# A change to a kernel

A Trainium2 kernel in raw Bass. Each change is traced through the code before it is run; then its result is given, and at the end why.

## The inputs

From the reference program:

~~~python
D_MODEL = 1024
BATCH = 1
SEQ = 256
DEPTH = 2
N_MEM = 256
EPS = 1e-6
A_WIDTH = 512
CONV_WIDTH = 3
POOL_WINDOWS = (2, 4, 8, 16)
POOL_GROUP = 128
B_WIDTH = 512
C_HEADS = 8
C_LATENT = 128
C_HEAD_DIM = 64
IDX_HEADS = 8
IDX_DIM = 64
DSA_TOPK_MAX = 256
Q_BLOCK = 128
REL_BUCKETS = 32
REL_MAX_DIST = 128
D_HEADS = 4
D_KEY = 128
D_VAL = 128
CHUNK = 64
X_HEADS = 4
X_HEAD_DIM = 256
N_KEYS = 128
N_EXPERTS = 16384
PEER_HEADS = 8
PEER_QDIM = 256
PEER_HALF = 128
PEER_TOPK = 16
PEER_BLOCK = 128
EVEN_SPLITS = (512, 512, 512, 512)
ODD_SPLITS = (1024, 128, 512, 64, 8, 512, 512, 512, 512)
EVEN_IN = 2048
ODD_IN = 3784
MIX_WIDTH = 1024
BLOCK = 128
MLA_HEADS = 8
MLA_Q_LORA = 256
MLA_KV_LORA = 128
MLA_NOPE = 64
MLA_ROPE = 32
MLA_V = 64
ROPE_BASE = 10000.0
DIL_HEADS = 8
DIL_HEAD_DIM = 64
DIL_PATTERNS = ((128, 1), (512, 4), (2048, 16))
SWA_Q_HEADS = 16
SWA_KV_HEADS = 2
SWA_HEAD_DIM = 64
SWA_WINDOW = 128
D_FF = -(-8 * D_MODEL // (3 * 256)) * 256
N_ODD = DEPTH // 2
def setup_inputs(seed=0):
    out = dict(first_inputs(seed))
    for name, value in second_inputs(seed + 1).items():
        if name != "x":
            out[name + "_2"] = value
    return out
def setup_inputs(seed=0):
    import zlib
    import numpy as np
    out = dict(_drawn_inputs(seed))
    spreads = {}
    factors = {'even_pool_scale': 2.901,
     'odd_kv_norm': 8.0,
     'odd_hg_norm': 6.684,
     'mem_norm': 5.988,
     'xattn_norm': 7.456,
     'peer_norm': 4.487,
     'e_q_norm_2': 7.498,
     'e_kv_norm_2': 4.002,
     'ffn_norm_2': 2.745,
     'o_sinks_2': 3.558}
    for name, (base, spread) in spreads.items():
        noise = np.random.default_rng([zlib.crc32(name.encode()), seed]).standard_normal(out[name].shape)
        drawn = base * np.exp(spread * noise) if base else spread * noise
        out[name] = __import__('jax').numpy.asarray(drawn.astype(out[name].dtype))
    for name, factor in factors.items():
        out[name] = (out[name] * factor).astype(out[name].dtype)
    return out
~~~

## The kernel

This version passes the check below. Parts that the changes do not touch are left out, as marked.

~~~python
from contextlib import ExitStack
import concourse.bass as bass
from concourse import mybir
import numpy as np
P = 128
T = 256
NT = T // P
D = 1024
DC = D // P
EPS = 1e-6
BLK = 1024
SLOTS = 2
# ... lines 13 to 18 left out
NEG = -1.0e30
# ... lines 20 to 23 left out
D_FF = 2816
# ... lines 25 to 43 left out
NORMS = [("mix0", DC, "mix_norm", 0), ("mem", DC, "mem_norm", 0), ("x0", DC, "xattn_norm", 0),
# ... lines 45 to 48 left out
NORM_NO = {n[0]: i for i, n in enumerate(NORMS)}
# ... lines 50 to 53 left out
def attention_items(kind):
    heads = {"x0": 4, "x1": 4, "dsa": 8, "mla": 16, "swa": 16}[kind]
# ... lines 56 to 64 left out
def plan_groups():
# ... lines 66 to 87 left out
    def keys_values(l):
# ... lines 89 to 92 left out
        for hh in range(2):
            for tt in range(NT):
                g((x + "v", hh, tt), "act")
            for kp in range(4):
                blocks.append(((x + "v", hh, kp), ("rows", x + "v", hh, kp) if kp < 3 else (x + "v", hh, NT - 1)))
# ... lines 98 to 194 left out
    for m in range(13):
        g(("mla_in", m), "act")
        blocks.append((("mla_in", m, 0), ("mla_in", m)))
# ... lines 198 to 203 left out
    for kp in range(4):
        blocks.append((("vb", kp), ("rows", "vb", kp) if kp < 3 else ("vb", NT - 1)))
# ... lines 206 to 216 left out
    att("mla", "dve")
# ... lines 218 to 231 left out
    lin("swa_in", 9, "act")
# ... lines 233 to 235 left out
    att("swa", "dve")
# ... lines 237 to 242 left out
def build_stacks(nc, x, mem, vecs, cst, w_stream, iw_w, sinks, rel_bias, c_cnt, c_neg, c_masks, c_bucket,
                 c_rope, c_dil, c_swa, out):
    groups, blocks = plan_groups()
    NO = {key: n for n, (key, _) in enumerate(groups)}
    BNO = {key: n for n, (key, _) in enumerate(blocks)}
    reader = ["dve" if r == "both" else r for _, r in groups]
# ... lines 249 to 254 left out
    bank_of, before, holder, turn = [], [], {}, 0
    for n, (key, _) in enumerate(groups):
# ... lines 257 to 263 left out
    with ExitStack() as ctx:
        def sb(name, shape, dt=F32):
            return ctx.enter_context(nc.sbuf_tensor(name, shape, dt))
        def sem(name):
            return ctx.enter_context(nc.semaphore(name))
        def stage(*wanted):
            with ExitStack() as scope:
                held = [scope.enter_context(nc.sbuf_tensor(name, [P] + list(shape), dt)) for name, shape, dt in wanted]
                return [t[tuple([slice(None)] * (len(w[1]) + 1))] for t, w in zip(held, wanted)]
        AR = 32768 - DC * T
        h = stage(("h_before", [AR], F32), ("h", [DC, T], F32))[1]
        (gates,) = stage(("gates", [N_KEYS, T], F32))
        h_back, sums = stage(("h_back", [DC, T], F32), ("sums", [NT, D], F32))
        MEM0, ATT0 = AR - 2 * DC * T, AR - 2 * DC * T - 9344
        _, memH, memL = stage(("mem_before", [MEM0], F32), ("memH", [DC, T], F32R), ("memL", [DC, T], F32R))
        _, att_L, att_P, att_PT, att_O, att_OTH, att_OTL = stage(
# ... lines 280 to 282 left out
        ev_pv, ev_u, ev_c, ev_b, ev_cu, ev_z, ev_s0, ev_s1, ev_s2, ev_s3, ev_pool, ev_cnt, ycat, poolH, poolL, \
            ycatH, ycatL, mem_raw = stage(
# ... lines 285 to 291 left out
        _, rel_bucket, rel_rows = stage(("rel_before", [MEM0 - 1024], F32), ("rel_bucket", [512], F32),
                                        ("rel_rows", [512], F32))
        x_k, x_v, x_q = stage(("x_k", [8, 256], F32), ("x_v", [2, 1024], F32), ("x_q", [8, 256], F32))
        pr_qH, pr_qL, pr_s, pr_w, pr_v, pr_i, pr_if, pr_c, pr_cw, pr_eq, pr_m, x1_k, x1_v = stage(
            ("pr_qH", [16, 256], F32R), ("pr_qL", [16, 256], F32R), ("pr_s", [2, 16, 128], F32),
            ("pr_w", [16, 128], F32), ("pr_v", [2, 16, 16], F32), ("pr_i", [2, 16, 16], F32),
            ("pr_if", [2, 16, 16], F32), ("pr_c", [8, 256], F32), ("pr_cw", [8, 256], F32), ("pr_eq", [2048], F32),
            ("pr_m", [14, 8, 16], F32), ("x1_k", [2, 256], F32), ("x1_v", [2, 512], F32))
        pr_tv, pr_px, pr_pa, pr_pb, pr_paf, pr_pbf = [pr_m[:, k] for k in range(6)]
        pr_e, pr_g, pr_i1, pr_i2 = [[pr_m[:, 6 + 2 * k], pr_m[:, 7 + 2 * k]] for k in range(4)]
        od_q, od_ckv, od_ik, od_iq, od_hq, od_hf, od_hg, od_hi, od_ckvn, od_ckvT, od_iw, od_sel, od_relb, \
            od_yH, od_yL, od_neg, od_rel, od_sc, hg_A, hg_f, hg_QL0, hg_QL1, hg_KL0, hg_KL1, hg_dq, hg_dk, \
            hg_dq1, hg_dk1, hg_mask, hg_S, hg_X = stage(
                ("od_q", [8, 256], F32), ("od_ckv", [256], F32), ("od_ik", [256], F32), ("od_iq", [4, 256], F32),
                ("od_hq", [4, 256], F32), ("od_hf", [4, 256], F32), ("od_hg", [4, 256], F32),
                ("od_hi", [2, 512], F32), ("od_ckvn", [256], F32), ("od_ckvT", [2, 128], F32),
                ("od_iw", [2, 8], F32), ("od_sel", [2, 256], F32),
                ("od_relb", [16, 256], F32), ("od_yH", [8, 256], F32R), ("od_yL", [8, 256], F32R),
                ("od_neg", [2, 256], F32), ("od_rel", [2, 256], F32), ("od_sc", [2, 256], F32),
                ("hg_A", [1024], F32), ("hg_f", [1024], F32), ("hg_QL0", [1024], F32), ("hg_QL1", [1024], F32),
                ("hg_KL0", [1024], F32), ("hg_KL1", [1024], F32), ("hg_dq", [512], F32), ("hg_dk", [512], F32),
                ("hg_dq1", [512], F32), ("hg_dk1", [512], F32),
                ("hg_mask", [8, 128], F32), ("hg_S", [8, 128], F32), ("hg_X", [4, 128], F32))
        hg_QL, hg_KL, hg_k = [hg_QL0, hg_QL1], [hg_KL0, hg_KL1], od_hf
        hg_dqs, hg_dks = [hg_dq, hg_dq1], [hg_dk, hg_dk1]
        hg_o = hg_A.rearrange("p (a b) -> p a b", a=4)
# ... lines 318 to 329 stand in the diff
        sb("arena", [P, 32768])
        (sq,) = stage(("sq", [DC, T], F32))
        (onehot,) = stage(("onehot", [16, P], F32))
        act_in, wgtH, wgtL = stage(("act_in", [4, T], F32), ("wgtH", [2, T], F32R), ("wgtL", [2, T], F32R))
        sb("shared", [P, DC * T])
        hnH, hnL = sb("hnH", [P, DC, T], F32R), sb("hnL", [P, DC, T], F32R)
        ring = sb("ring", [P, SLOTS, 2 * BLK])
        wH, wL = sb("wH", [P, NBUF, BLK], F32R), sb("wL", [P, NBUF, BLK], F32R)
        act_out = sb("act_out", [P, 2, T])
        root_sb = act_out[:, 0, :]
        vec = sb("vec", [P, NVEC])
        con = sb("con", [P, NCST])
        iww = sb("iww", [P, DC, 8])
        snk = sb("snk", [P, 16])
        rb = sb("rb", [32, 8])
        slotT = sb("slotT", [P, 3, T])
        small = sb("small", [P, 96])
        eps = small[:, 80:81]
# ... lines 348 to 366 left out
        group_done = sem("group_done")
        read_by = {"act": sem("read_by_act"), "dve": sem("read_by_dve")}
        bank_high = sem("bank_high")
        slot_in = [sem(f"slot_in{i}") for i in range(SLOTS)]
        w_high, w_low = sem("w_high"), sem("w_low")
        v_done = sem("v_done")
        values, highs = sem("values"), sem("highs")
        sq_done, hn_done, gathered = sem("sq_done"), sem("hn_done"), sem("squares_gathered")
        chain_v, chain_a = sem("chain_v"), sem("chain_a")
        x_in, mem_in, con_in, cst_in, cnt_in, odd_in_s, rb_in, ml_in, sw_in = [
            sem(n) for n in ("x_in", "mem_in", "tables_in", "small_weights_in", "cnt_in", "odd_consts_in", "relb_in", "mla_consts_in",
                             "swa_bias_in")]
        h_parked, h_back_in, kv_back_in = [sem(n) for n in ("h_parked", "h_back_in", "x1_kv_back_in")]
        kv_parked = [sem(f"x1_kv_parked{i}") for i in range(2)]
        zero_done, ev_y, pooled = sem("zero_done"), sem("ev_y"), sem("pooled")
        att_logits, att_probs = sem("att_logits"), sem("att_probs")
        tops, exps, picks = sem("tops"), sem("exps"), sem("picks")
        onehots, weighted, wgt_high, wgt_low = [sem(n) for n in ("onehots", "weighted", "wgt_high", "wgt_low")]
        u_done, u_read, g_done, g_read = [sem(n) for n in ("u_done", "u_read", "g_done", "g_read")]
        act_parked = [sem(f"act_parked{i}") for i in range(2)]
        act_back = [sem(f"act_back{i}") for i in range(4)]
        act_sums, dve_sums = sem("act_sums"), sem("dve_sums")
        bucket_in, table_out, rows_out = [sem(n) for n in ("bucket_in", "rel_table_out", "relb_rows_out")]
        lb_max, lb_exp = sem("lb_max"), sem("lb_exp")
        hg_sig, hg_ln, hg_diff, hg_exp, hg_prod = [sem(n) for n in ("hg_sig", "hg_ln", "hg_diff", "hg_exp", "hg_prod")]
# ... lines 392 to 397 stand in the diff
        def relevance(tt, hd):
            if tt:
                return (hg_QL1, hg_KL1)[hd // 4][:, hd % 4 * T:(hd % 4 + 1) * T]
            return od_rel[:, hd % 2, 0:P]
        def freed_by(b):
            return blocks[b][1]
        def last_read(b):
            key = freed_by(b)
            if key[0] == "rows":
                return NO[(*key[1:-1], 0)] - 0.5
            if key[0] == "act":
                return len(groups)
            if key[0] == "ffd":
                return NO[(f"ffn{key[1]}d", key[2])] - 0.5
            return NO[(f"peer{key[1]}slotT", NT - 1)] if key[0] == "peer" else NO[key]
        def split_high(eng, b, i=0):
            eng.wait_ge(slot_in[b // 2 % SLOTS], i * 16 + 16 * (b // 4 + 1))
            if b >= NBUF:
# ... lines 416 to 420 left out
                elif key[0] == "rows":
# ... lines 422 to 426 left out
            eng.activation(wH[:, b % NBUF, :], raw(b), ACT.Copy).then_inc(w_high, 1)
# ... lines 428 to 446 left out
        def read_of(eng, key):
            n = NO[key]
            feed(eng, n)
            eng.wait_ge(read_by[reader[n]], rank[n])
# ... lines 451 to 455 left out
        for kind in ("x0", "dsa", "x1", "mla", "swa"):
# ... lines 457 to 462 left out
        ATT_SCALE = {"x0": 1.0, "x1": 1.0, "dsa": 128 ** -0.5, "swa": 64 ** -0.5}
        def att_scale(kind, hd):
            if kind == "mla":
                return 96 ** -0.5 if hd < 8 else 64 ** -0.5
            return ATT_SCALE[kind]
        def att_bias(kind, hd, tt):
            if kind == "dsa":
                return od_relb[:, tt * 8 + hd, :]
            if kind == "mla":
                return ml_neg[:, tt, :] if hd < 8 else ml_dil[:, (hd - 8) * 2 + tt, :]
            return sw_bias[:, hd * 2 + tt, :]
        ATT_V = {"x0": 256, "x1": 256, "dsa": 128, "mla": 64, "swa": 64}
# ... lines 475 to 487 left out
        def _(sp):
# ... lines 489 to 505 left out
        def _(pool):
            pool.dma_start(mem_raw, mem).then_inc(mem_in, 16)
            pool.dma_start(rel_bucket[0:32], c_bucket).then_inc(bucket_in, 16)
            for dst, src in ((iww[:, :, :], iw_w), (snk[:, :], sinks),
                             (rb[:, :], rel_bias)):
                pool.dma_start(dst, src).then_inc(cst_in, 16)
# ... lines 512 to 515 left out
            def park(l):
                pool.wait_ge(read_by["dve"], rank[NO[(f"x{l}o", DC - 1)]])
# ... lines 518 to 545 left out
            added(pool, "peer0")
            pool.dma_start(od_neg, c_neg).then_inc(odd_in_s, 16)
            pool.dma_start(hg_mask, c_masks).then_inc(odd_in_s, 16)
            pool.memset(hg_S, 0.0).then_inc(zero_done, 1)
            pool.memset(hg_KL0, 0.0).then_inc(zero_done, 1)
            pool.memset(hg_QL1, 0.0).then_inc(zero_done, 1)
            pool.memset(hg_KL1, 1.0).then_inc(zero_done, 1)
            pool.wait_ge(zero_done, 6)
            pool.memset(hg_KL1.rearrange("p (a b) -> p a b", b=P)[:, :, 0:1], 0.0).then_inc(zero_done, 1)
            pool.memset(hg_QL0, 0.0).then_inc(zero_done, 1)
            pool.wait_ge(group_done, NO[("iw", NT - 1)] + 1)
            pool.wait_ge(rows_out, 16)
            for tt in range(NT):
                src = bass.AP(tensor=relb_dram.tensor, offset=T - 1 - tt * P, ap=[[8 * 512 - 1, P], [512, 8], [1, T]])
                pool.dma_start(od_relb[:, tt * 8:(tt + 1) * 8, :], src).then_inc(rb_in, 16)
            pool.wait_ge(group_done, NO[("dsa", "OT", NT - 1, 1)] + 1)
            for buf in kv_parked:
                pool.wait_ge(buf, 16 * 6)
            pool.dma_start(x_k, x1k_dram).then_inc(kv_back_in, 16)
# ... lines 565 to 574 stand in the diff
            for i, (hd, tt) in enumerate(attention_items("swa")):
                if i >= DEEP:
                    probs_done(pool, "swa", i - DEEP)
                span = att_span("swa", tt)
                pool.tensor_copy(att_L[:, i % DEEP, span:span + 1], snk[:, hd:hd + 1]).then_inc(sink_set, 1)
        @block.tensor
        def _(pe):
            at = [0]
            stands = [0]
            def bank(key):
                n = NO[key]
                assert n == at[0], (key, n, at[0])
                at[0] += 1
                reused(n)
                return psum[bank_of[n]]
            def reused(n):
                if before[n] is not None:
                    pe.wait_ge(read_by[reader[before[n]]], rank[before[n]])
            def w(key):
# ... lines 594 to 598 left out
            def product(dst, left, right, start, stop):
                (lh, ll), (rh, rl) = left, right
                pe.matmul(dst, lh, rh, start=start, stop=False, skip_group_check=True)
                pe.matmul(dst, lh, rl, start=False, stop=False, skip_group_check=True)
                return pe.matmul(dst, ll, rh, start=False, stop=stop, skip_group_check=True)
# ... lines 604 to 623 left out
            def lin(name, ms, src, nk=DC, per=1, width=P, rows=T, first=None, ready=None):
# ... lines 625 to 658 left out
            def spin(turns):
# ... lines 660 to 662 left out
                for _ in range(turns):
                    pe.matmul(psum[bank_of[n]][:, :], wH[:, b % NBUF, 0:P], wH[:, b % NBUF, 0:512], start=True, stop=True)
            def attention(kind, q_of, k_of, v_of):
                items = attention_items(kind)
                base = att_base[kind]
                hv = ATT_V[kind]
                for i in range(len(items) + ATT_LAG_O):
                    if i < len(items):
                        hd, tt = items[i]
                        span = att_span(kind, tt)
                        ps = bank((kind, "S", i))
                        qs, ks = q_of(hd), k_of(hd)
                        for c in range(len(qs)):
                            last = pe.matmul(ps[:, 0:span], qs[c][:, tt * P:(tt + 1) * P], ks[c][:, 0:span],
                                             start=(c == 0), stop=(c == len(qs) - 1))
                        last.then_inc(group_done, 1)
                    if i == ATT_LAG_PT:
                        spin(10)
                    j = i - ATT_LAG_PT
                    if 0 <= j < len(items):
                        hd, tt = items[j]
                        ps = bank((kind, "PT", j))
                        probs_done(pe, kind, j)
                        for s in range(att_span(kind, tt) // P):
                            last = pe.transpose(ps[:, s * P:(s + 1) * P], att_P[:, j % DEEP, s * P:(s + 1) * P], ident)
                        last.then_inc(group_done, 1)
                    j = i - ATT_LAG_O
                    if 0 <= j < len(items):
                        hd, tt = items[j]
                        ps = bank((kind, "O", j))
                        read_of(pe, (kind, "PT", j))
                        ns = att_span(kind, tt) // P
                        for s in range(ns):
                            last = pe.matmul(ps[:, 0:hv], att_PT[:, j % DEEP, s * P:(s + 1) * P], v_of(hd, s),
                                             start=(s == 0), stop=(s == ns - 1))
                        last.then_inc(group_done, 1)
                read_of(pe, (kind, "O", len(items) - 1))
                for tt in range(NT):
                    for half in range(2):
                        ps = bank((kind, "OT", tt, half))
                        for c in range(4):
                            cc = half * 4 + c
                            last = pe.transpose(ps[:, c * P:(c + 1) * P], att_O[:, tt, cc * P:(cc + 1) * P], ident)
                        last.then_inc(group_done, 1)
# ... lines 707 to 713 left out
            def cross(l):
# ... lines 715 to 725 left out
                attention(x, lambda hd: [x_q[:, 2 * hd + c, :] for c in range(2)],
# ... lines 727 to 730 left out
            def peer(l):
# ... lines 732 to 750 left out
                def evacuated(b):
                    pe.wait_ge(read_by[reader[held[b]]], rank[held[b]])
# ... lines 753 to 955 left out
            attention("dsa", lambda hd: [od_q[:, hd, :]], lambda hd: [od_ckvn], lambda hd, s: od_ckvT[:, s, :])
# ... lines 957 to 972 left out
            lin("mla_in", range(3), hn, first=lambda k: normed("mix2", k))
            for m in range(3, 13):
                lin("mla_in", [m], hn, width=96 if m in n96 else P)
# ... lines 976 to 981 left out
            for b in range(4):
                for e in range(2):
                    for s in range(2):
                        ps = bank(("uq", 2 * b + e, s))
                        blk = w(("uq", b))
                        for k in range(2):
                            o = ((e * 2 + s) * 2 + k) * 96
                            last = product(ps[0:96, 0:T], both(blk, FULL, slice(o, o + 96)),
                                           both((ml_nH, ml_nL), FULL, k), k == 0, k == 1)
                        last.then_inc(group_done, 1)
            for hd in range(8):
                ps = bank(("uk", hd))
                product(ps[0:96, 0:T], both(w(("uk",)), FULL, slice(hd * 96, (hd + 1) * 96)),
                        both((ml_nH, ml_nL), FULL, 2), True, True).then_inc(group_done, 1)
            for tt in range(NT):
                ps = bank(("va", tt))
                product(ps[:, :], both((ml_nH, ml_nL), FULL, 2, slice(tt * P, (tt + 1) * P)),
                        both(w(("va",)), FULL, slice(0, 512)), True, True).then_inc(group_done, 1)
# ... lines 1000 to 1009 stand in the diff
            ffn(0)
            rms("mix3")
            lin("swa_in", range(9), hn, first=lambda k: normed("mix3", k))
# ... lines 1013 to 1020 stand in the diff
            ffn(1)
            rms("final2")
            assert at[0] == len(groups)
        @block.scalar
        def _(act):
            links, reads, splits = [0], [0], [0]
            fed[id(act)] = [0, split_high, lambda b: True]
            def link(ins):
                links[0] += 1
                ins.then_inc(chain_a, 1)
                act.wait_ge(chain_a, links[0])
            def take(key):
                assert reader[NO[key]] == "act" and rank[NO[key]] == reads[0] + 1, key
                reads[0] += 1
                return filled(act, key)
            def root(key, n, dst=root_sb, cols=T):
                if key[0] == "norm" and key[1] not in ("mem", "x0"):
                    assert rank[NO[key]] == reads[0] + 1, key
# ... lines 1039 to 1041 left out
                else:
                    ps = take(key)
                act.activation(dst, ps[:, 0:cols], ACT.Sqrt, bias=eps,
                               scale=1.0 / n).then_inc(read_by["act"], 1)
            def high(dst, src, key=None):
# ... lines 1047 to 1051 left out
                act.activation(dst, src, ACT.Copy).then_inc(highs, 1)
            def high_of(key, dst, scale=1.0, src=lambda ps: ps[:, 0:T]):
                ps = filled(act, key)
                act.activation(dst, src(ps), ACT.Copy, scale=scale).then_inc(bank_high, 1)
# ... lines 1056 to 1061 left out
                        act.wait_ge(mem_in, 16)
                    elif name == "mix0":
                        act.wait_ge(x_in, 16)
                    elif name == "mix2":
                        act.wait_ge(hn_done, DC * NORM_NO["final"] + c + 1)
                    else:
                        adds = {"final": "peer1", "final2": "ffn1"}.get(name)
                        order = list(ADDS)
                        added(act, adds or order[order.index(name) - 1], c)
                    if i and c == 0 and name != "mix2":
                        act.wait_ge(hn_done, DC * i)
                    act.activation(sq[:, c, :], src[:, c, :], ACT.Square).then_inc(sq_done, 1)
                root(("norm", name), D)
                if name not in ("final", "final2"):
                    for c in range(DC):
                        high((memH if name == "mem" else hnH)[:, c, :], sq[:, c, :])
                        if c == 1:
                            feed(act, NO[("norm", name)] + 1)
# ... lines 1080 to 1085 stand in the diff
                act.activation(small[:, 82:83], eps, ACT.Exp)
                for i in range(len(items) + ATT_LAG_O):
                    if i < len(items):
                        hd, tt = items[i]
                        span = att_span(kind, tt)
                        b = base + i
                        if kind in ("x0", "x1"):
                            ps = take((kind, "S", i))
                        feed(act, NO[(kind, "S", i)])
                        if kind in ("mla", "swa"):
                            read_of(act, (kind, "S", i))
                        else:
                            act.wait_ge(att_logits, b + 1)
                        if i >= DEEP:
                            act.wait_ge(group_done, NO[(kind, "PT", i - DEEP)] + 1)
                        if i >= 8:
                            read_of(act, (kind, "O", i - 8))
                        nmax, total = small[:, i % 8:i % 8 + 1], small[:, 8 + i % 8:9 + i % 8]
                        if kind in ("x0", "x1"):
                            act.activation(att_P[:, i % DEEP, 0:span], ps[:, 0:span], ACT.Exp, bias=nmax,
                                           accum_out=total).then_inc(read_by["act"], 1)
                        else:
                            ext = span + (1 if kind == "swa" else 0)
                            if kind == "swa":
                                act.wait_ge(sink_set, i + 1)
                            act.activation(att_P[:, i % DEEP, 0:ext], att_L[:, i % DEEP, 0:ext], ACT.Exp, bias=nmax,
                                           scale=-1.0, accum_out=total).then_inc(att_probs, 1)
                    j = i - ATT_LAG_PT
                    if 0 <= j < len(items):
                        hd, tt = items[j]
                        span = att_span(kind, tt)
                        ps = take((kind, "PT", j))
                        if j >= DEEP:
                            act.wait_ge(group_done, NO[(kind, "O", j - DEEP)] + 1)
                        act.activation(att_PT[:, j % DEEP, 0:span], ps[:, 0:span], ACT.Copy).then_inc(read_by["act"], 1)
                for tt in range(NT):
                    for half in range(2):
                        high_of((kind, "OT", tt, half), att_OTH[:, half * 4:half * 4 + 4, tt * P:(tt + 1) * P],
                                src=lambda ps: ps[:, :].rearrange("p (a b) -> p a b", a=4))
            def cross(l):
                x = f"x{l}"
                if l == 0:
                    for m in range(8):
                        copy((x + "k", m), x_k[:, m, :])
                    squares(x)
                    for hh in range(2):
                        for tt in range(NT):
                            copy((x + "v", hh, tt), x_v[:, tt, hh * 512:(hh + 1) * 512], cols=512)
                else:
                    squares(x)
                for m in range(8):
                    copy((x + "q", m), x_q[:, m, :], scale=X_SCALE)
                attention(x)
            def peer(l):
                p = f"peer{l}"
                squares(p)
                for b in range(2):
                    for m in PEER_MS[b]:
                        high_of((p + "q", m), pr_q[0][:, m, :])
                    for tt in range(NT):
                        for f in range(2):
                            copy((p + "s", tt, b, f),
                                 pr_s[:, tt, 8 * b + 4 * f:8 * b + 4 * f + 4, :].rearrange("p a b -> p (a b)"), cols=512)
                if l == 0:
                    for m in range(8):
                        if m >= 2:
                            act.wait_ge(kv_parked[m % 2], 16 * (m // 2))
                        copy(("x1k", m), x1_k[:, m % 2, :])
                    for hh in range(2):
                        for tt in range(NT):
                            if hh:
                                act.wait_ge(kv_parked[tt], 16 * 5)
                            copy(("x1v", hh, tt), x1_v[:, tt, :], cols=512)
# ... lines 1159 to 1171 left out
                def gated(i, j):
                    act.wait_ge(g_done, i * 4 + (l * T // 4 + j + 1))
                    act.activation(gates[:, :, bass.ds(i * 16 + 4 * j, 4)],
                                   psacc[j][:, :].rearrange("p (t n) -> p n t", t=4), ACT.Copy).then_inc(g_read, 1)
# ... lines 1176 to 1179 left out
                def weights_high(i, c):
# ... lines 1181 to 1183 left out
                    act.activation(wgtH[:, c % 2, :].unsqueeze(1), gates[:, bass.ds(i * 4 + c, 1), :],
                                   ACT.Copy).then_inc(wgt_high, 1)
# ... lines 1186 to 1197 left out
                for tt in range(NT):
                    ps = take((p + "slotT", tt))
                    act.activation(slotT[:, :, tt * P:(tt + 1) * P], ps[:, 0:3 * P].rearrange("p (a b) -> p a b", a=3),
                                   ACT.Copy).then_inc(read_by["act"], 1)
# ... lines 1202 to 1204 left out
                for buf in kv_parked:
                    act.wait_ge(buf, 16 * 6)
# ... lines 1207 to 1235 left out
                for half in range(2):
                    act.activation(sums[:, 0, half * 512:(half + 1) * 512], psacc[half][:, :],
                                   ACT.Copy).then_inc(act_sums, 1)
            def ffn(l):
                f = f"ffn{l}"
                squares(f)
                for m in range(FC):
                    ps = take((f + "gu", m, 0))
                    if m >= 2:
                        read_of(act, (f + "gu", m - 2, 1))
                    act.activation(ff_s[:, m % 2, :], ps[:, 0:T], ACT.Silu).then_inc(read_by["act"], 1)
# ... lines 1247 to 1254 left out
            ps = take(("relb",))
            act.activation(rel_rows[0:8], ps[0:8, :], ACT.Copy).then_inc(read_by["act"], 1)
            for m in range(16):
                dst = ev_pv[:, m, 16:272] if m < 4 else (ev_u, ev_c, ev_b)[(m - 4) % 3][:, (m - 4) // 3, :]
                copy(("even_in", m), dst)
# ... lines 1260 to 1272 left out
            def odd_in(*ms):
                for m in ms:
                    copy(("odd_in", m), od[m])
# ... lines 1276 to 1282 left out
            def scores(tt):
                if tt:
                    act.wait_ge(group_done, NO[("level", LEVELS[-1], 1)] + 1)
                for hd in range(8):
                    ps = take(("is", tt, hd))
                    if tt == 0 and hd >= 2:
                        act.wait_ge(rel_used, hd - 1)
                    act.activation(relevance(tt, hd), ps[:, 0:(tt + 1) * P], ACT.Relu,
                                   scale=64 ** -0.5).then_inc(read_by["act"], 1)
            odd_in(CKV)
            act.wait_ge(read_by["act"], reads[0])
# ... lines 1294 to 1296 left out
            act.wait_ge(read_by["act"], reads[0])
# ... lines 1298 to 1302 left out
            copy(("ckvT",), od_ckvT.rearrange("p a b -> p (a b)"))
# ... lines 1304 to 1310 left out
            copy(("hi", 0), od_hi[:, 0, :], cols=512)
            decays(32, 64)
            copy(("hi", 1), od_hi[:, 1, :], cols=512)
# ... lines 1314 to 1318 left out
            act.wait_ge(read_by["act"], reads[0])
            act.activation(od_hg, od_hg, ACT.Silu).then_inc(silu_s, 1)
            odd_in(0, 1)
            copy(("level256",), hg_X.rearrange("p a b -> p (a b)"), cols=512)
            scores(0)
            odd_in(2)
            scores(1)
            for hd in range(4):
                copy(("ho", hd), hg_o[:, hd, :])
            act.wait_ge(read_by["act"], reads[0])
            act.activation(sq[:, 0:4, :], hg_o, ACT.Square).then_inc(ho_sq_s, 1)
            odd_in(3)
            root(("ho_sq",), 128, small[:, 48:56], 8)
            odd_in(4, 5, 6, 7)
            for half in range(2):
                high(od_yH[:, 4 + 2 * half:6 + 2 * half, :], hg_o[:, 2 * half:2 * half + 2, :],
                     ("ho_root", half))
            attention("dsa")
            for j in range(4):
                high_of(("yc", j), od_yH[:, j, :])
            cross(1)
            peer(1)
# ... lines 1341 to 1349 stand in the diff
                        act.activation(sq[:, c, :], src, ACT.Square).then_inc(cq_sq_s, 1)
                if m == 6:
                    root(("cq_sq",), 256)
                if m == 8:
                    act.wait_ge(values, splits[0] + 2)
                    root(("ckv2_sq",), 128)
                    for c in range(3):
                        high(ml_nH[:, c, :], ml_nf[:, c, :])
            for tt in range(NT):
                copy(("vb", tt), ml_vB[:, tt, :], cols=512)
            for hd in range(8):
                copy(("uk", hd), ml_k[0:64, hd, :], rows=64)
            for tt in range(NT):
                copy(("va", tt), ml_vA[:, tt, :], cols=512)
# ... lines 1364 to 1371 stand in the diff
            ffn(1)
            squares("final2")
            assert reads[0] == seen["act"]
        @block.vector
        def _(dve):
            links, reads, splits = [0], [0], [0]
            fed[id(dve)] = [0, split_low, lambda b: not any(b in r for r in pools)]
            def link(ins):
                links[0] += 1
                ins.then_inc(chain_v, 1)
                dve.wait_ge(chain_v, links[0])
            def take(key):
                assert reader[NO[key]] == "dve" and rank[NO[key]] == reads[0] + 1, key
                reads[0] += 1
                return filled(dve, key)
            def root(key, dst=root_sb):
                read_of(dve, key)
                link(dve.reciprocal(dst, dst))
            def low(dst, src, part):
                splits[0] += 1
                dve.wait_ge(highs, splits[0])
                return dve.tensor_tensor(dst, src, part.bitcast(F32), ALU.subtract)
            def low_of(key, dst, part, src=lambda ps: ps[:, 0:T]):
                ps = take(key)
                dve.wait_ge(bank_high, both_no[key] + 1)
                dve.tensor_tensor(dst, src(ps), part.bitcast(F32), ALU.subtract).then_inc(read_by["dve"], 1)
            def rms(name):
                _, _, gain, col = NORMS[NORM_NO[name]]
                src = mem_raw if name == "mem" else h
                dst = h if name == "final" else sq
# ... lines 1402 to 1406 left out
                dve.wait_ge(read_by["act"], rank[n])
                link(dve.reciprocal(root_sb, root_sb))
                for c in range(DC + 1):
                    if c == 3:
                        feed(dve, n + 1)
                    if c < DC:
                        dve.scalar_tensor_tensor(dst[:, c, :], src[:, c, :], V(gain, col + c), root_sb,
# ... lines 1414 to 1424 left out
            def add(name, nxt):
                for m in range(DC):
                    ps = take((ADDS[name], m))
                    dve.tensor_tensor(h[:, m, :], h[:, m, :], ps[:, 0:T], ALU.add).then_inc(read_by["dve"], 1)
                    gather(nxt, m - 1)
            def attention(kind):
# ... lines 1431 to 1433 left out
                for i in range(len(items) + ATT_LAG_O):
                    if i < len(items):
# ... lines 1436 to 1445 left out
                        else:
                            ps = take((kind, "S", i))
# ... lines 1448 to 1450 left out
                            if kind == "dsa":
                                dve.scalar_tensor_tensor(L[:, 0:span], ps[:, 0:span], scale, bias, ALU.mult,
                                                         ALU.add).then_inc(read_by["dve"], 1)
                                dve.wait_ge(read_by["dve"], reads[0])
                                logits, bias, turned = L[:, 0:span], od_sel[:, tt, 0:span], -1.0
                            if kind == "swa":
# ... lines 1457 to 1460 left out
                            else:
                                last.then_inc(read_by["dve"], 1)
                    j = i - ATT_LAG_O
                    if 0 <= j < len(items):
# ... lines 1465 to 1468 left out
                        ps = take((kind, "O", j))
                        dve.tensor_scalar(att_O[:, tt, hd * hv:(hd + 1) * hv], ps[:, 0:hv], inv, None,
                                          ALU.mult).then_inc(read_by["dve"], 1)
# ... lines 1472 to 1476 left out
            def peer(l):
# ... lines 1478 to 1507 left out
                for tt in range(NT):
# ... lines 1509 to 1525 left out
                    for s, (pos, dst) in enumerate(((pr_paf, pr_i1[tt]), (pr_pbf, pr_i2[tt]))):
                        link(dve.tensor_tensor(eq, spread(pos, 3, KTOP), ranks, ALU.is_equal))
                        link(dve.tensor_tensor(eq, eq, spread(ix[:, :, s, :], 2, KTOP), ALU.mult))
                        link(dve.tensor_reduce(dst, eq, AX.X, ALU.add))
# ... lines 1530 to 1539 left out
                def rows(i, j):
# ... lines 1541 to 1557 left out
                for j in range(4):
                    rows(0, j)
                    split_low(dve, b0 + POOLED + j)
                with dve.Fori(1, T // 16) as i:
                    for j in range(4):
                        rows(i, j)
# ... lines 1564 to 1589 left out
                for c in range(DC):
                    ps = take((p + "turned", c))
                    dve.tensor_tensor(h[:, c, :], h_back[:, c, :], ps[:, 0:T], ALU.add).then_inc(read_by["dve"], 1)
                    gather("final" if l else "mix1", c - 1)
            def cross(l):
# ... lines 1595 to 1598 left out
                attention(x)
                add(x, f"peer{l}")
            def ffn(l):
                f = f"ffn{l}"
                rms(f)
                for m in range(FC):
                    read_of(dve, (f + "gu", m, 0))
                    ps = take((f + "gu", m, 1))
                    if m >= 2:
                        dve.wait_ge(ff_low, l * FC + m - 1)
                    dve.tensor_tensor(ff_f[:, m % 2, :], ff_s[:, m % 2, :], ps[:, 0:T],
                                      ALU.mult).then_inc(read_by["dve"], 1)
# ... lines 1611 to 1631 left out
            for k in range(4):
                s = 1 << k
                lo = 2 * s - 1
                link(dve.tensor_tensor(ev_sum[k][:, k:4, lo:272], prev[:, k:4, lo:272], prev[:, k:4, lo - s:272 - s],
# ... lines 1636 to 1656 left out
            for j in range(4):
                ps = take(("pool", j))
                dve.wait_ge(bank_high, both_no[("pool", j)] + 1)
                dve.scalar_tensor_tensor(ycatL[:, 4 + j, :], ps[:, 0:T], V("even_pool_scale", j),
                                         ycatH[:, 4 + j, :].bitcast(F32), ALU.mult,
                                         ALU.subtract).then_inc(read_by["dve"], 1)
# ... lines 1663 to 1684 left out
            def halves(buf, odd, s):
                return buf.rearrange("p (n o s) -> p n o s", o=2, s=s)[:, :, odd, :]
# ... lines 1687 to 1714 left out
            def keep(lv):
                li = LEVELS.index(lv)
                mask = spread(hg_mask[:, li, :].bitcast(U32), 1, 4)
                for half in range(2):
                    ps = take(("level", lv, half))
                    dve.copy_predicated(hg_S[:, half * 4:half * 4 + 4, :], mask,
                                        ps[:, :].rearrange("p (a b) -> p a b", a=4)).then_inc(read_by["dve"], 1)
                dve.wait_ge(read_by["dve"], reads[0])
# ... lines 1723 to 1731 left out
            for tt in range(NT):
                ps = take(("iw", tt))
                dve.tensor_scalar(od_iw[:, tt, :], ps[:, 0:8], 8 ** -0.5, None, ALU.mult).then_inc(read_by["dve"], 1)
# ... lines 1735 to 1786 left out
            for half in range(2):
                ps = take(("ho_root", half))
                two = hg_o[:, 2 * half:2 * half + 2, :]
                dve.tensor_tensor(two, two, ps[:, :].rearrange("p (a b) -> p a b", a=2),
                                  ALU.mult).then_inc(read_by["dve"], 1)
# ... lines 1792 to 1795 left out
            attention("dsa")
# ... lines 1797 to 1804 left out
            read_of(dve, ("mla_in", 4))
            r = slice(64, 96)
            dve.tensor_tensor(ml_t[r, 0, :], ml_kr[r, 0, :], ml_rope[r, 0, :], ALU.mult)
            link(dve.tensor_tensor(ml_t[r, 1, :], ml_kr[r, 1, :], ml_rope[r, 1, :], ALU.mult))
            link(dve.tensor_tensor(ml_k[r, :, :], spread(ml_t[r, 0, :], 1, 8), spread(ml_t[r, 1, :], 1, 8), ALU.add))
            root(("cq_sq",))
            for c in range(2):
                dve.scalar_tensor_tensor(ml_nf[:, c, :], ml_cq[:, c, :], V("e_q_norm_2", c), root_sb,
                                         ALU.mult, ALU.mult).then_inc(values, 1)
            root(("ckv2_sq",))
            dve.scalar_tensor_tensor(ml_nf[:, 2, :], ml_ckv, V("e_kv_norm_2", 0), root_sb, ALU.mult,
                                     ALU.mult).then_inc(values, 1)
            for c in range(3):
                low(ml_nL[:, c, :], ml_nf[:, c, :], ml_nH[:, c, :]).then_inc(mla_n, 1)
            r = slice(0, 96)
            for hd in range(8):
                for s in range(2):
                    ps = take(("uq", hd, s))
                    dve.tensor_tensor(ml_t[r, s, :], ps[r, 0:T], ml_rope[r, s, :], ALU.mult).then_inc(read_by["dve"], 1)
                dve.wait_ge(read_by["dve"], reads[0])
                dve.tensor_tensor(ml_q[r, hd, :], ml_t[r, 0, :], ml_t[r, 1, :], ALU.add).then_inc(mla_qk, 1)
                dve.wait_ge(mla_qk, hd + 1)
            attention("mla")
# ... lines 1828 to 1832 left out
            attention("swa")
# ... lines 1834 to 1837 left out
def _tables():
# ... lines 1839 to 1869 left out
    swa = np.stack([np.where(near[:, tt], -8 * sl * dist[:, tt], 8 * NEG) for sl in slopes for tt in range(NT)],
                   1).astype(f)
    return dict(cst=cst, c_cnt=cnt, c_neg=neg, c_masks=masks, c_bucket=onehot, c_rope=rope, c_dil=dil, c_swa=swa)
def _weight_stream(a):
# ... lines 1874 to 1878 left out
    even, odd, mla = a["even_w_in"][0], a["odd_w_in"][0], a["e_w_in_2"][0]
# ... lines 1880 to 1884 left out
    kr = mla[:, 384:416]
    zeros = np.zeros((D, 64), np.float32)
    mla_cols = [mla[:, 0:128], mla[:, 128:256], mla[:, 256:384], np.concatenate([zeros, kr], 1),
                np.concatenate([zeros, kr[:, 16:32], kr[:, 0:16]], 1)]
    mla_cols += [mla[:, 416 + m * P:416 + (m + 1) * P] for m in range(8)]
# ... lines 1890 to 1893 left out
    for n, (key, _) in enumerate(blocks):
# ... lines 1895 to 1931 left out
        elif name == "mla_in":
            b = cut(mla_cols[m], slice(None))
        elif name == "vb":
            b = cut(mla[m * 256:(m + 1) * 256, 1440:1952], slice(None))
# ... lines 1936 to 1952 left out
        elif name in ("ffn0d", "ffn1d"):
            rows = slice(key[2] * 1024, min((key[2] + 1) * 1024, D_FF))
            b = cut(a["f_w_down_2"][int(name[3])][rows], slice(m * P, (m + 1) * P))
        elif name == "swa_in":
# ... lines 1957 to 1969 left out
def kernel(**inputs):
# ... lines 1971 to 1980 left out
    arrays["vecs"] = np.concatenate([columns(a[name]) for name, _ in VECS], 1)
# ... lines 1982 to 1996 left out
~~~

## The check

Each version is built for the chip and then run in the instruction-level simulator with its race detector on. The run must end, and the outputs must be finite and agree with the reference within bounds. A version can fail by a data race, a semaphore race, a deadlock, NaN or inf, wrong values, a read of memory that it has not written, or a refusal by the build. The simulator fills memory that was never written with NaN and refuses most reads of bytes that still belong to an earlier tile.

## Change 1, to the kernel above

~~~diff
--- before.py
+++ after.py
@@ -318,12 +318,12 @@
         ml_cq, ml_ckv, ml_kr, ml_qB, ml_kB, ml_vB, ml_nH, ml_nL, ml_q, ml_k, ml_vA, ml_rope, ml_t, ml_neg, \
             ml_dil, ml_nf = stage(
                 ("ml_cq", [2, 256], F32), ("ml_ckv", [256], F32), ("ml_kr", [2, 256], F32), ("ml_qB", [4, 256], F32),
-                ("ml_kB", [4, 256], F32), ("ml_vB", [2, 512], F32),
+                ("ml_kB", [2, 4, 256], F32), ("ml_vB", [2, 512], F32),
                 ("ml_nH", [3, 256], F32R), ("ml_nL", [3, 256], F32R), ("ml_q", [8, 256], F32),
                 ("ml_k", [8, 256], F32), ("ml_vA", [2, 512], F32), ("ml_rope", [2, 256], F32),
                 ("ml_t", [2, 256], F32), ("ml_neg", [2, 256], F32), ("ml_dil", [16, 256], F32),
                 ("ml_nf", [3, 256], F32))
-        sw_q, sw_k, sw_v, sw_bias = stage(("sw_q", [8, 256], F32), ("sw_k", [256], F32), ("sw_v", [2, 128], F32),
+        sw_q, sw_k, sw_v, sw_bias = stage(("sw_q", [8, 256], F32), ("sw_k", [2, 256], F32), ("sw_v", [2, 128], F32),
                                           ("sw_bias", [32, 256], F32))
         ff_s, ff_f, ff_aH, ff_aL = stage(("ff_s", [2, 256], F32), ("ff_f", [2, 256], F32),
                                          ("ff_aH", [FC, 256], F32R), ("ff_aL", [FC, 256], F32R))
@@ -392,6 +392,7 @@
         ho_sq_s, silu_s, hg_y, ho_spread = sem("ho_squares"), sem("hg_silu"), sem("hg_y"), sem("ho_roots_spread")
         ckv_sq_s, ckvn_s, rel_used = sem("ckv_sq"), sem("ckvn"), sem("rel_used")
         cq_sq_s, mla_n, mla_qk, ff_low = sem("cq_sq"), sem("mla_normed"), sem("mla_qk"), sem("ff_low")
+        zero_rows = sem("zero_rows")
         sinks_turned = sem("sinks_turned")
         eps_set, sink_set = sem("eps_set"), sem("sink_set")
         out_done, ffd_done, rows_done = sem("out_done"), sem("ffn_down_block_done"), sem("row_block_done")
@@ -565,10 +566,18 @@
             pool.dma_start(x_v, x1v_dram).then_inc(kv_back_in, 16)
             park(1)
             added(pool, "peer1")
+            pool.memset(ml_kB[64:128, 0], 0.0).then_inc(zero_rows, 1)
+            pool.memset(ml_kB[0:64, 1], 0.0).then_inc(zero_rows, 1)
+            pool.wait_ge(zero_rows, 1)
+            pool.memset(ml_q[96:128], 0.0).then_inc(zero_rows, 1)
+            pool.wait_ge(zero_rows, 3)
+            pool.memset(ml_k[96:128], 0.0).then_inc(zero_rows, 1)
             pool.dma_start(ml_neg, c_neg).then_inc(ml_in, 16)
             pool.dma_start(ml_rope, c_rope).then_inc(ml_in, 16)
             pool.dma_start(ml_dil, c_dil).then_inc(ml_in, 16)
             added(pool, "ffn0")
+            pool.memset(sw_k[64:128, 0], 0.0).then_inc(zero_rows, 1)
+            pool.memset(sw_k[0:64, 1], 0.0).then_inc(zero_rows, 1)
             pool.dma_start(sw_bias, c_swa).then_inc(sw_in, 16)
             pool.wait_ge(sinks_turned, 1)
             read_of(pool, ("mla", "OT", NT - 1, 1))
@@ -1000,10 +1009,9 @@
             read_of(pe, ("va", 1))
             spin(6)
             pe.wait_ge(mla_qk, 8)
-            def half_rows(buf, c, lo):
-                return buf[64 * lo:64 * lo + 64, c, :]
-            attention("mla", lambda hd: [ml_q[0:96, hd, :]] if hd < 8 else [half_rows(ml_qB, (hd - 8) // 2, hd % 2)],
-                      lambda hd: [ml_k[0:96, hd, :]] if hd < 8 else [half_rows(ml_kB, (hd - 8) // 2, hd % 2)],
+            pe.wait_ge(zero_rows, 4)
+            attention("mla", lambda hd: [ml_q[:, hd, :]] if hd < 8 else [ml_qB[:, (hd - 8) // 2, :]],
+                      lambda hd: [ml_k[:, hd, :]] if hd < 8 else [ml_kB[:, hd % 2, (hd - 8) // 2, :]],
                       lambda hd, s: (ml_vA if hd < 8 else ml_vB)[:, s, (hd % 8) * 64:(hd % 8 + 1) * 64])
             read_of(pe, ("mla", "OT", NT - 1, 1))
             lin("e_out", range(8), (att_OTH, att_OTL))
@@ -1013,8 +1021,8 @@
             token_major([("sv", tt) for tt in range(NT)], [("sv",)], hn, cols=128)
             spin(6)
             read_of(pe, ("sv", 1))
-            attention("swa", lambda hd: [half_rows(sw_q, hd % 8, hd // 8)],
-                      lambda hd: [sw_k[64 * (hd // 8):64 * (hd // 8) + 64, :]],
+            pe.wait_ge(zero_rows, 6)
+            attention("swa", lambda hd: [sw_q[:, hd % 8, :]], lambda hd: [sw_k[:, hd // 8, :]],
                       lambda hd, s: sw_v[:, s, (hd // 8) * 64:(hd // 8 + 1) * 64])
             read_of(pe, ("swa", "OT", NT - 1, 1))
             lin("o_out", range(8), (att_OTH, att_OTL))
@@ -1080,6 +1088,10 @@
             def copy(key, dst, rows=P, cols=T, scale=1.0):
                 ps = take(key)
                 act.activation(dst, ps[0:rows, 0:cols], ACT.Copy, scale=scale).then_inc(read_by["act"], 1)
+            def copy_halves(key, dst):
+                ps = take(key)
+                act.activation(dst[0:64, 0], ps[0:64, 0:T], ACT.Copy)
+                act.activation(dst[64:128, 1], ps[64:128, 0:T], ACT.Copy).then_inc(read_by["act"], 1)
             def attention(kind):
                 items = attention_items(kind)
                 base = att_base[kind]
@@ -1341,9 +1353,12 @@
             squares("final")
             squares("mix2")
             ml = [ml_cq[:, 0, :], ml_cq[:, 1, :], ml_ckv, ml_kr[0:96, 0, :], ml_kr[0:96, 1, :]] + [
-                b[:, m, :] for b in (ml_qB, ml_kB) for m in range(4)]
+                ml_qB[:, m, :] for m in range(4)]
             for m in range(13):
-                copy(("mla_in", m), ml[m], rows=96 if m in (3, 4) else P)
+                if m < 9:
+                    copy(("mla_in", m), ml[m], rows=96 if m in (3, 4) else P)
+                else:
+                    copy_halves(("mla_in", m), ml_kB[:, :, m - 9, :])
                 if m == 2:
                     act.wait_ge(read_by["act"], reads[0])
                     for c, src in enumerate((ml_cq[:, 0, :], ml_cq[:, 1, :], ml_ckv)):
@@ -1364,8 +1379,9 @@
             attention("mla")
             ffn(0)
             squares("mix3")
-            for m in range(9):
-                copy(("swa_in", m), sw_q[:, m, :] if m < 8 else sw_k)
+            for m in range(8):
+                copy(("swa_in", m), sw_q[:, m, :])
+            copy_halves(("swa_in", 8), sw_k)
             for tt in range(NT):
                 copy(("sv", tt), sw_v[:, tt, :], cols=P)
             attention("swa")
~~~

### Trace

1. The diff, hunk by hunk.
- Stage hunk: `ml_kB` goes from `[4, 256]` to `[2, 4, 256]`, and `sw_k` from `[256]` to `[2, 256]`. Every later member of those two stages moves.
- Semaphore hunk: adds `zero_rows`.
- Pool hunk: four memsets after `added(pool, "peer1")` and two after `added(pool, "ffn0")`, with waits at 1 and 3.
- PE hunks: `half_rows` goes; mla and swa operands become 128 rows high; waits at 4 and 6.
- ACT hunks: `copy_halves` writes rows 0-63 into half 0 and rows 64-127 into half 1, for `("mla_in", 9..12)` and `("swa_in", 8)`.

2. Semaphore counts. The Pool increments are 1, 2 (`ml_kB`), 3 (`ml_q`), 4 (`ml_k`), then 5, 6 (`sw_k`). `pool.wait_ge(zero_rows, 1)` can pass with one of the two memsets outstanding. Does it guard anything? The next memset writes `ml_q`, which is disjoint from `ml_kB`, so no data rests on it. The wait at 3 follows exactly three increments. PE's 4 and 6 are each the whole count issued so far. Increments 5 and 6 sit behind `added(pool, "ffn0")`, which needs PE to have passed mla attention, so 5 cannot stand in for 4. One engine makes all the increments, and no cycle appears: the first four need only peer1, the last two only ffn0.

3. Are the zeroed bytes free by then? `ml_kB` now covers words 2304-4352 of the arena, over `sums` (2048-4096) and over `gates`. `added(pool, "peer1")` follows the DVE additions of the `turned` banks, which follow PE's reads of `sums`. For `sw_k`, words 2048-2560 lie over `ff_aH`. The ffn0 additions come after the down products that read it. Both close on those waits, though the body of `added` is left out.

4. Who fills each newly read row? `ml_q`: rows 0-95 by DVE (`ml_q[r, hd, :]`), 96-127 by Pool. `ml_k`: 0-63 by ACT (`uk`), 64-95 by DVE, 96-127 by Pool. `ml_kB` half 0: 0-63 by ACT, 64-127 by Pool; half 1 the reverse. `ml_qB`: all 128 rows by `copy`. For `hd=8`, `ml_kB[:, 0, 0, :]` has zeros in rows 64-127, so the other head's q rows add zero. For `hd=15`, `ml_kB[:, 1, 3, :]` is right too. No NaN comes from unwritten rows.

5. `copy_halves` puts its increment on the second activation only. PE then waits on a later `read_by["act"]` value (`read_of(pe, ("va", 1))`, `read_of(pe, ("sv", 1))`). The Trainium skill's PSUM page calls the ScalarE queue strict FIFO, and the increment fires on completion of the later instruction. The reader count still rises once per key. Memset starts at partitions 0, 64 and 96 stay inside SBUF, which Pool may write.

6. Where do the moved buffers land? `stage` opens a scope, takes addresses and releases them, so each stage taken before `arena` starts again at arena word 0. The mla stage after the change:
- `ml_cq` 0-512, `ml_ckv` to 768, `ml_kr` to 1280, `ml_qB` to 2304
- `ml_kB` to 4352, `ml_vB` to 5376, `ml_nH` to 6144, `ml_nL` to 6912
- `ml_q` to 8960, `ml_k` to 11008, `ml_vA` to 12032
- `ml_rope` to 12544, `ml_t` to 13056, `ml_neg` to 13568
- `ml_dil` 13568-17664, `ml_nf` 17664-18432

The attention buffers stand at `ATT0 = AR - 2*DC*T - 9344` = 30720 - 4096 - 9344 = 17280. Their sizes are left out, but `MEM0` = 26624 is exactly 9344 words above, and the `_` first member matches the `("mem_before", [MEM0], F32)` form. The printed names put `att_L` first.

7. Does that overlap matter? Before, `ml_dil` ended at 16640, and only `ml_nf[2]` (17152-17408) ran past 17280. `ml_nf` is dead before attention: its readers are `high(ml_nH...)` and `low(ml_nL...)`. Now `ml_nf` lies wholly in the attention area, still dead by then. But `ml_dil` also crosses, by 384 words. Entry 14 is 17152-17408 and entry 15 is 17408-17664. `ml_dil` is live throughout mla attention: `att_bias` returns `ml_dil[:, (hd - 8) * 2 + tt, :]` for `hd >= 8`, so entries 14 and 15 belong to head 15, the last one.

8. By hand. The DMA `pool.dma_start(ml_dil, c_dil)` fills 13568-17664 long before mla. Item 0 (`hd=0`, if the items run head by head; the order is left out) has DVE write `L[0:span]` into slot 0 from 17280. Item 1 writes slot 1. `att_O`, `att_OTH` and `att_OTL` need 2048 words each, leaving 3200 for `att_L`, `att_P` and `att_PT`. With `DEEP` 4 that fits rows of 272, 272 and 256, which is inferred, not printed. Slot 0 then starts at 17280 and slot 1 at 17552. A 256-wide write to slot 1 covers 17552-17808, which holds columns 144-255 of entry 15. A middle trip, item 17, writes them again, and so does item 29. At item 31 (`hd=15, tt=1`) DVE reads entry 15 as the bias and receives earlier logits in those columns. Nothing reloads `ml_dil`.

9. Is this a race first? DVE both writes `att_L` and reads the bias, in its own queue, with waits between items. ACT only reads `att_L`. The DMA precedes all of it. So the bytes are ordered but wrong. They are finite: they are logits, with no unwritten memory among them. Where the dilated mask should hold a large negative, a small logit stands, so head 15 attends to masked keys for 128 queries, and its output goes through `e_out` into `h`.

10. The sw stage: 2048 + 512 + 256 + 8192 = 11008, below 17280. It does not reach the attention area.

11. Weighing. Semaphores, zeroing, row coverage and the head mapping hold. The grown `ml_kB` pushes the live `ml_dil` past `ATT0`, under the logits buffer. The unseen attention stage lines and the item order are the only doubt. The forecast is finite wrong values from the last dilated head.

Verdict before the run: it gives wrong values (chance of passing: 17 in 100).

### Result

The version read memory that it had not written, or went out of bounds.

~~~text
RuntimeError: Attempt to read data for sbuf tensor ml_dil (id: 103) accessed memory that's potentially conflicting with
  - att_L (line 271, 
~~~

## Trying a fix

Steps 6 to 8 of the trace found this fault. The message names their pair: the refused read is of `ml_dil`, ending at word 17664, and the conflicting owner is `att_L`, starting likely at `ATT0`, word 17280. Line 271, given for `att_L`, is the allocation line in `stage`, which every member shares. A repair can take 384 or more words from in front of `ml_dil`.

~~~diff
--- before.py
+++ after.py
@@ -316,11 +316,11 @@
         hg_dqs, hg_dks = [hg_dq, hg_dq1], [hg_dk, hg_dk1]
         hg_o = hg_A.rearrange("p (a b) -> p a b", a=4)
-        ml_cq, ml_ckv, ml_kr, ml_qB, ml_kB, ml_vB, ml_nH, ml_nL, ml_q, ml_k, ml_vA, ml_rope, ml_t, ml_neg, \
-            ml_dil, ml_nf = stage(
+        ml_cq, ml_ckv, ml_kr, ml_qB, ml_kB, ml_vB, ml_nH, ml_nL, ml_q, ml_k, ml_vA, ml_rope, ml_neg, \
+            ml_dil, ml_t, ml_nf = stage(
                 ("ml_cq", [2, 256], F32), ("ml_ckv", [256], F32), ("ml_kr", [2, 256], F32), ("ml_qB", [4, 256], F32),
                 ("ml_kB", [2, 4, 256], F32), ("ml_vB", [2, 512], F32),
                 ("ml_nH", [3, 256], F32R), ("ml_nL", [3, 256], F32R), ("ml_q", [8, 256], F32),
                 ("ml_k", [8, 256], F32), ("ml_vA", [2, 512], F32), ("ml_rope", [2, 256], F32),
-                ("ml_t", [2, 256], F32), ("ml_neg", [2, 256], F32), ("ml_dil", [16, 256], F32),
+                ("ml_neg", [2, 256], F32), ("ml_dil", [16, 256], F32), ("ml_t", [2, 256], F32),
                 ("ml_nf", [3, 256], F32))
         sw_q, sw_k, sw_v, sw_bias = stage(("sw_q", [8, 256], F32), ("sw_k", [2, 256], F32), ("sw_v", [2, 128], F32),
~~~

With `ml_t` behind it, `ml_dil` covers 13056-17152 and ends 128 words below 17280. `ml_t` takes 17152-17664, but DVE alone uses it, and its last read precedes `attention("mla")` in the same queue with a wait on `mla_qk`. `ml_nf` keeps its place and is dead too. No count and no stage total changes. The remaining risk is a fault in the new zero rows or half copies that the first message hid; a pass is likely. Chance of passing: 85 in 100.

The patched version failed with a data race.

~~~text
RaceCondition: Serialization hazard (Pool instruction with Q7 core 0 writing SBUF partitions 64-79 then Pool instruction with Q7 core 4 writing SBUF partitions 64-79): the earlier instruction is Pool instruction #174 and engine Pool is only synchronized with Pool instructions through #170 when the current instruction issues; two Q7 cores both reading, or both writing, the same 16 SBUF partitions at the same time can corrupt data and hang the Pool engine (seen on trn2 hardware). Make the Pool engine wait for the earlier instruction's completion before it issues the current one.
Earlier instruction:
I-419 :  PL Memset wait:S[read_by_dve]>=290 out=[dt.float32@sw_k_set+32768:[[512, 64], [1, 256]]] mode=Const constant=0  update:S[zero_rows]++1
Current instruction:
[cut]
~~~

### A second try, on top of the first

The first fault is gone, and another that it hid now shows. The earlier instruction, Pool #174, is `pool.memset(sw_k[64:128, 0], 0.0)`. Its start partition is 64, so core 0 writes 64-79. An operand from partition 0 over 128 rows gives those rows to core 4. The current instruction is cut, but is likely the first swa `pool.tensor_copy` into `att_L`. Pool is synchronized only through #170. Its waits on `sinks_turned` and on mla's last `OT` do not cover the `sw_k` memsets, because PE waits for 6 only after mla. The change added these memsets without a Pool wait. Pool must see all six increments before the copies. The wait at 1 before `ml_q[96:128]` guards the same hazard, where cores 2 and 3 wrote 96-127; 2 makes it a full count.

~~~diff
--- before.py
+++ after.py
@@ -569,5 +569,5 @@
             pool.memset(ml_kB[64:128, 0], 0.0).then_inc(zero_rows, 1)
             pool.memset(ml_kB[0:64, 1], 0.0).then_inc(zero_rows, 1)
-            pool.wait_ge(zero_rows, 1)
+            pool.wait_ge(zero_rows, 2)
             pool.memset(ml_q[96:128], 0.0).then_inc(zero_rows, 1)
             pool.wait_ge(zero_rows, 3)
@@ -580,4 +580,5 @@
             pool.memset(sw_k[0:64, 1], 0.0).then_inc(zero_rows, 1)
             pool.dma_start(sw_bias, c_swa).then_inc(sw_in, 16)
+            pool.wait_ge(zero_rows, 6)
             pool.wait_ge(sinks_turned, 1)
             read_of(pool, ("mla", "OT", NT - 1, 1))
~~~

The wait for 6 puts both `sw_k` memsets before every swa copy, so cores 0 and 4 cannot share 64-79. Six increments in all exist, each issued earlier in Pool's queue, so neither wait can block for ever. The copies all start at partition 0 and agree on their cores. No space moves. A later fault in the swa operands or the half copies could still show, which leaves a modest risk. Chance of passing: 88 in 100.

The patched version passed the check.

The run confirms both overlaps between tiles and cores gone in the simulator; the patched version was not run on a chip. Moving `ml_t` and waiting for 6 cure the two faults, and the whole change stays. The wait raised from 1 to 2 is extra order: the run before reached #174 with it at 1, and its added memset writes only rows 0-63. No run tested it alone. Nor do the cores need all six increments before the copies: the sixth memset writes rows 0-63 with cores 0 to 3, as the copies do, so a wait for 5, which counts #174, would part the cores (not run). The current instruction was guessed as a sink copy.

## Why change 1 failed

For the first fault the deciding rule is the check's own: the simulator refuses most reads of bytes that belong to another tile. Before the change `ml_dil` ended at 16640, below `ATT0`. `ml_nf` ended at 17408, past it, but its last readers precede attention. A chip would be harmed too (not run): if `att_L` starts at `ATT0`, as the order of the names suggests, logits replace mask entries that nothing reloads. The sizes in that `stage` call and the item order are in left-out lines.

For the second, a Pool compute instruction counts its Q7 cores from the operand's start partition. The Trainium skill's GPSIMD page says that consecutive Pool instructions are not a barrier between those cores. Two cores both reading, or both writing, the same 16 partitions need a wait on the earlier instruction's completion or an explicit drain between them, and the hazard is real on trn2. Before the change Pool wrote no `sw_k` rows, so no memset starting at 64 stood ahead of the sink copies.

The trace in hindsight. Steps 6 to 8 reached the first fault; the addresses of steps 6 and 7 and the 384 words recount correctly. Step 9 went wrong. It asked only whether the bytes were ordered and finite, found "no unwritten memory among them", and so chose wrong values. It did not test the other half of the printed rule: the simulator "refuses most reads of bytes that still belong to an earlier tile". The refusal comes at the read, before any output is compared.

Step 8 settles on item 31 alone, and the message prints no item. Entry 14 (17152-17408) crosses 17280 as well, in its columns 128 to 255, if the span for `tt=0` goes that far.

The trace missed the second fault. Step 2 tested the wait at 1 by disjoint buffers and concluded that "no data rests on it". It did not ask which Q7 core writes which partitions, though that wait parts cores 2 and 3 from cores 0 and 1 on partitions 96-127. The same question, put to the `sw_k` memsets and the sink copies after them, shows the missing wait. Step 11 then repeated the verdict of finite wrong values and held the semaphores to be sound.

To carry over. When a buffer grows inside a packed `stage` list, add up the end of every later member that is still live against the next fixed base such as `ATT0`. Under this simulator, most reads through one name of bytes since written through another are refused before values are compared.
